# A change to a kernel

A Trainium2 kernel in raw Bass. Each change is traced through the code before it is run; then its result is given, and at the end why.

## The inputs

From the reference program:

~~~python
D_MODEL = 1024
BATCH = 1
SEQ = 512
DEPTH = 2
N_EVEN = (DEPTH + 1) // 2
N_ODD = DEPTH // 2
F32 = jnp.float32
NORM_EPS = 1e-6
D_FF = 2816
CONV_WIDTH = 4
LRU_WIDTH = D_MODEL // 2
LRU_BLOCKS = 8
LRU_BLOCK = LRU_WIDTH // LRU_BLOCKS
LRU_C = 8.0
RWKV_WIDTH = D_MODEL // 2
RWKV_HEADS = 8
RWKV_HEAD_DIM = RWKV_WIDTH // RWKV_HEADS
DECAY_RANK = 64
ICLR_RANK = 64
GATE_RANK = 128
RWKV_GN_EPS = 64e-5
SHIFT_WIDTH = 3 * RWKV_WIDTH + DECAY_RANK + ICLR_RANK + GATE_RANK
AB_IN = 2 * LRU_WIDTH + SHIFT_WIDTH
AB_MIX = LRU_WIDTH + RWKV_WIDTH
DN_HEADS = 8
DN_HEAD_DIM = 128
DN_WIDTH = DN_HEADS * DN_HEAD_DIM
DN_CHUNK = 64
C_IN = 4 * DN_WIDTH + 2 * DN_HEADS
kernel_name = 'hybrid_rglru_rwkv7_gdn_macaron'
~~~

The reference program's inputs, by name, type and shape:

~~~text
x: float32 [1, 512, 1024]
ffn_norm: float32 [2, 2, 1024]
ffn_w_gate: float32 [2, 2, 1024, 2816]
ffn_w_up: float32 [2, 2, 1024, 2816]
ffn_w_down: float32 [2, 2, 2816, 1024]
mix_norm: float32 [2, 1024]
final_norm: float32 [1024]
ab_w_in: float32 [1, 1024, 2816]
lru_conv_w: float32 [1, 4, 512]
lru_conv_b: float32 [1, 512]
lru_gate_a_w: float32 [1, 8, 64, 64]
lru_gate_a_b: float32 [1, 512]
lru_gate_x_w: float32 [1, 8, 64, 64]
lru_gate_x_b: float32 [1, 512]
lru_a_param: float32 [1, 512]
rwkv_mu: float32 [1, 1792]
rwkv_w0: float32 [1, 512]
rwkv_w2: float32 [1, 64, 512]
rwkv_a0: float32 [1, 512]
rwkv_a2: float32 [1, 64, 512]
rwkv_g2: float32 [1, 128, 512]
rwkv_k_k: float32 [1, 512]
rwkv_k_a: float32 [1, 512]
rwkv_r_k: float32 [1, 8, 64]
rwkv_ln_w: float32 [1, 512]
rwkv_ln_b: float32 [1, 512]
ab_w_out: float32 [1, 1024, 1024]
c_w_in: float32 [1, 1024, 4112]
dn_conv_w: float32 [1, 4, 3072]
dn_A_log: float32 [1, 8]
dn_dt_bias: float32 [1, 8]
dn_norm: float32 [1, 128]
c_w_out: float32 [1, 1024, 1024]
~~~

## The kernel

This version passes the check below. Parts that the changes do not touch are left out, as marked.

~~~python
from contextlib import ExitStack, contextmanager
import concourse.bass as bass
import numpy as np
from concourse import mybir
ALU = mybir.AluOpType
ACT = mybir.ActivationFunctionType
F32 = mybir.dt.float32
F32R = mybir.dt.float32r
P = 128
SEQ = 512
D_MODEL = 1024
D_FF = 2816
# ... lines 13 to 32 left out
for _name, _n in [
    ("ffn_norm", 4 * KB), ("mix_norm", 2 * KB), ("final_norm", KB),
    ("lru_conv_w", 16), ("lru_conv_b", 4), ("lru_gate_a_b", 4), ("lru_gate_x_b", 4), ("lru_a_param", 4),
    ("rwkv_mu", 14), ("rwkv_w0", 4), ("rwkv_a0", 4), ("rwkv_k_k", 4), ("rwkv_k_a", 4), ("rwkv_r_k", 4),
# ... lines 37 to 53 left out
class Steps:
    def __init__(self, eng, sem):
        self.eng, self.sem, self.base, self.n = eng, sem, 0, 0
    def inc(self, ins):
        ins.then_inc(self.sem, 1)
        self.n += 1
    def wait(self):
        self.eng.wait_ge(self.sem, self.base + self.n)
    def link(self, ins):
        self.inc(ins)
        self.wait()
# ... lines 65 to 69 left out
def layout(inputs):
# ... lines 71 to 76 left out
    packed = {
# ... lines 78 to 81 left out
        "rwkv_a0": cols(v["rwkv_a0"]), "rwkv_k_k": cols(v["rwkv_k_k"]), "rwkv_k_a": cols(v["rwkv_k_a"]),
# ... lines 83 to 106 left out
def hybrid_trunk_kernel(nc, x, params, const, w_gate, w_up, w_down, ab_in, ab_out, lru_a, lru_x,
# ... lines 108 to 132 left out
    with ExitStack() as ctx:
# ... lines 134 to 140 left out
        Q = 4 * SEQ
        X_AT = 0
        H_AT = X_AT + KB * SEQ
        ACT_AT = H_AT + 2 * KB * SEQ
# ... lines 145 to 170 left out
        def par(name, i=0):
            c = PARAMS[name][0] + i
            return PRM[:, c:c + 1]
# ... lines 174 to 199 left out
        XC, SIG = quad("XC", ACT_AT), quad("SIG", ACT_AT + Q)
        RG, IG = quad("RG", ACT_AT + 2 * Q), quad("IG", ACT_AT + 3 * Q)
        LA, LU = quad("LA", ACT_AT + 4 * Q), quad("LU", ACT_AT + 5 * Q)
        FACTORS = at("FACTORS", ACT_AT + 4 * Q, [P, 7, 4, SEQ])
        CUM, CPRE = quad("CUM", ACT_AT + 6 * Q), FACTORS[:, 0]
# ... lines 205 to 208 left out
        AL, KN, PINV = quad("AL", ACT_AT + 2 * Q), quad("KN", ACT_AT + 3 * Q), quad("PINV", ACT_AT + 5 * Q)
        T2, BV = quad("T2", ACT_AT + Q), quad("BV", ACT_AT + Q)
# ... lines 211 to 264 left out
        p_ready, low_ready, small_mm, low_read = sem("p_ready"), sem("low_ready"), sem("small_mm"), sem("low_read")
        cum_ready, exp_ready, kk_sq = sem("cum_ready"), sem("exp_ready"), sem("kk_sq")
# ... lines 267 to 352 left out
        after_ab = [
# ... lines 354 to 357 left out
            (ya_ready, 4), (ya_hi, 4), (ya_lo, 4), (z_kept, 14), (p_ready, 14), (low_ready, 2), (low_read, 8), (cum_ready, 2),
# ... lines 359 to 455 left out
        def _(pe):
# ... lines 457 to 572 left out
            def mix_out(phase, ready):
                n, c = norm_of[phase], base[phase] + AB_BLOCKS
                def rows_of(m, rows, wait):
                    more = (MORE_HI[:, m - 2], MORE_LO[:, m - 2]) if m in (2, 3) else None
                    unit(BANK[4 + m] if m < 4 else DOWN[m % 2], c + m, 0, (MIX_HI, MIX_LO), rows, rows[0] == 0, rows[-1] == KB - 1,
                         ready=ready if wait else None, at_col=rows[0], done=rows[-1] == KB - 1, weights=more)
# ... lines 579 to 590 left out
            for phase in plan:
# ... lines 592 to 609 left out
                if phase == "ab":
                    n, u0 = norm_of[phase], base[phase]
                    first_two(phase, (ab_bank(0), ab_bank(1)))
                    def aux_free(m):
                        if m in (4, 5):
                            pe.wait_ge(z_read, m - 1)
                        for name, first, count in ((gate_read, 0, 8), (low_read, 8, 8), (ss_max, 16, 4), (tr_read, 20, 4)):
# ... lines 617 to 623 left out
                    for t in range(2, AB_BLOCKS):
# ... lines 625 to 654 left out
                        if t == 20:
                            for b in range(4):
# ... lines 657 to 660 left out
                                pe.matmul(aux_bank(24 + b)[:, :], con("ones_half"), T2[:, b, :],
# ... lines 662 to 664 left out
                    def triangle_product(q, z):
# ... lines 666 to 673 left out
                        for r, a, c in four_ways:
                            cc = slice(c * CHUNK, (c + 1) * CHUNK)
                            mm = pe.matmul(head_block(4 * z + 2, a, c), AL[r, b, cc], CPRE[r, b, cc], start=True, stop=True)
# ... lines 677 to 684 left out
                    def back_product(q, z):
                        b = 2 * q + z
                        pe.wait_ge(mat_ready[z], 4 * q + 3)
                        for r, c in chunk_blocks():
                            cc = slice(c * CHUNK, (c + 1) * CHUNK)
                            mm = pe.matmul(BANK[4 * z + 2][r, cc], AL[r, b, cc], RF[r, b, cc], start=True, stop=True)
# ... lines 691 to 707 left out
                    for q in range(2):
# ... lines 709 to 717 left out
                        else:
# ... lines 719 to 722 left out
                            tokens_turned(4, AL, 0, upper=False, across=False)
# ... lines 724 to 772 left out
                    for c in range(NCHUNK):
# ... lines 774 to 781 left out
                        else:
                            pe.wait_ge(state_ready, c)
                            for b, r in heads_of:
                                mm = pe.matmul(scan_block(b, crossed(r) if b % 2 else r), CPRE[r, b, cc], SH[r, c, b, :], start=True, stop=True)
# ... lines 786 to 1086 left out
        def _(act):
# ... lines 1088 to 1176 left out
            for phase in plan:
# ... lines 1178 to 1227 left out
                if phase == "ab":
                    n, u0 = norm_of[phase], base[phase]
                    def sigmoids(k):
                        for b in range(4):
                            act.wait_ge(gate_mm, 4 * k + b + 1)
                            act.activation((RG, IG)[k][:, b, :], aux_bank(4 * k + b)[:, :], ACT.Sigmoid,
                                           bias=par(("lru_gate_a_b", "lru_gate_x_b")[k], b)).then_inc(gate_read, 1)
                    def decays(b):
                        for k in range(2):
                            m = 2 * b + k
                            act.wait_ge(small_mm, m + 1)
                            act.activation((SIG, AL)[k][:, b, :], aux_bank(8 + m)[:, :], ACT.Sigmoid,
                                           bias=par(("rwkv_w0", "rwkv_a0")[k], b)).then_inc(low_read, 1)
                    def conv_start(t):
                        act.wait_ge(z_read, t + 1)
                        act.activation(XC[:, t, :], PAD[:, t % 2, 3:3 + SEQ], ACT.Identity, scale=par("lru_conv_w", 12 + t),
                                       bias=par("lru_conv_b", t)).then_inc(conv_begun, 1)
                    for t in range(1, AB_BLOCKS):
# ... lines 1246 to 1264 left out
                        if t == 7:
# ... lines 1266 to 1269 left out
                            for b in range(4):
                                step.inc(act.activation(LA[:, b, :], RG[:, b, :], ACT.Exp, scale=LRU_NSCALE[:, b:b + 1]))
                            for b in range(4):
                                step.inc(act.activation(LU[:, b, :], RG[:, b, :], ACT.Tanh, scale=LRU_SCALE[:, b:b + 1]))
                        if t == 8:
# ... lines 1275 to 1277 left out
                            step.wait()
                            act.activation(CUM[:, :, :], LA[:, :, :], ACT.Square).then_inc(lru_sq, 1)
# ... lines 1280 to 1286 left out
                        if t == 10:
                            act.wait_ge(p_ready, 6)
                            for b in range(4):
                                act.activation(KKSQ[:, b, :], KF[:, b, :], ACT.Square, scale=par("rwkv_k_k", b)).then_inc(kk_sq, 1)
# ... lines 1291 to 1296 left out
                        if t == 14:
                            act.wait_ge(cum_ready, 1)
                            act.activation(PINV[:, :, :], CUM[:, :, :], ACT.Exp, scale=DECAY_C).then_inc(exp_ready, 1)
                        if t == 15:
                            act.wait_ge(exp_ready, 1)
                            act.wait_ge(cum_ready, 2)
                            act.activation(CUM[:, :, :], CUM[:, :, :], ACT.Exp, scale=-DECAY_C).then_inc(exp_ready, 1)
                            act.activation(CPRE[:, :, :], CPRE[:, :, :], ACT.Exp, scale=-DECAY_C).then_inc(exp_ready, 1)
# ... lines 1305 to 1326 left out
                if phase == "c":
# ... lines 1328 to 1331 left out
                    def piece():
                        g = next(pieces)
                        t, k = g // 4 - 1, g % 4
                        if k == 0 and 1 <= t < C_BLOCKS:
                            split_hi(u0 + t + 2, 0)
                        if k == 1 and 0 <= t < 24:
                            p, kind, s = t // 6, t % 6 // 2, t % 2
                            act.wait_ge(*c_z(t + 1))
                            if p >= 2:
                                act.wait_ge(*(c_qk_mm, c_out_mm, c_vtr_mm)[kind](2 * (p - 2) + s + 1))
                            act.activation(c_place(t)[:, :], PAD[:, t % 2, 3:3 + SEQ], ACT.Copy,
                                           scale=par("dn_conv_w", 72 + C_ORDER[t])).then_inc(c_tap.sem, 1)
                        u = t - 1
                        if k == 2 and 0 <= u < C_BLOCKS:
                            act.wait_ge(*(c_conv if u < 24 else c_z)(u + 1))
                            if u:
                                act.wait_ge(*c_silu(u))
                            act.activation(TANH[:, :], c_place(u)[:, :] if u < 24 else c_place(u), ACT.Tanh,
                                           scale=0.5).then_inc(c_tanh.sem, 1)
                        v = t - 2
                        if k == 3 and 24 <= v < 30:
                            if v == 24:
                                for s in range(2):
                                    act.wait_ge(*c_out_mm(4 + s + 1))
                            mixed_hi_copy(v - 24)
# ... lines 1357 to 1360 left out
                    def roots(p):
                        if p < 4:
                            act.wait_ge(*c_kn(p + 1))
                            step.inc(act.activation(LNK, KSS, ACT.Ln))
                        if p:
                            act.wait_ge(*c_ov(p))
                            step.inc(act.activation(RN, OV, ACT.Ln))
                        step.wait()
# ... lines 1369 to 1372 left out
                    def heads_back(p):
                        for s in range(2):
                            act.wait_ge(*c_ot_mm(2 * p + s + 1))
                            act.activation(O[:, 2 * p + s, :], banks(s)[2][:, :], ACT.Copy, scale=par("dn_norm")).then_inc(c_o.sem, 1)
# ... lines 1377 to 1535 left out
        def _(pool):
            def residual(n, i, j):
# ... lines 1538 to 1542 left out
                pool.tensor_tensor(ACC[:, :], ACC[:, :], US[:, j, :], ALU.add).then_inc(acc_ready[j], 1)
# ... lines 1544 to 1559 left out
            def triangle(q, z):
# ... lines 1561 to 1564 left out
                pool.tensor_tensor(w["TM"][:, :, :], w["TT"][:, :, :], half("ident"), ALU.subtract).then_inc(tm_ready[z], 1)
# ... lines 1566 to 1572 left out
            def branch_lo(b):
                pool.wait_ge(ya_hi, b + 1)
                pool.tensor_tensor(YA_LO[:, b, :], GG[:, b, :], YA_HI[:, b, :].bitcast(F32), ALU.subtract).then_inc(ya_lo, 1)
# ... lines 1576 to 1581 left out
            def stage(q, l):
# ... lines 1583 to 1588 left out
                pool.tensor_copy(STAGE[:, 0, :], (KF, AL)[q][:, l, :]).then_inc(staged, 1)
            step = Steps(pool, pool_step)
            clear(0)
            for phase in plan:
                if phase == "ab":
# ... lines 1594 to 1600 left out
                    fold(0, CPRE, 2)
# ... lines 1602 to 1611 left out
                    fold(1, CPRE, 2)
# ... lines 1613 to 1616 left out
                if phase == "c":
                    pool.wait_ge(unit_done, base[phase])
                    pool.memset(XTF_C[:, :, :], 0.0).then_inc(c_xtf_zero.sem, 1)
                    for p in range(HEADS // 2):
                        if p:
# ... lines 1622 to 1625 left out
                            pool.tensor_tensor(C_TM[:, :, :], C_TM[:, :, :], half("ident"), ALU.subtract).then_inc(c_tm.sem, 1)
# ... lines 1627 to 1651 left out
        def _(vec):
            def split_more(c, m, high, low):
                vec.wait_ge(hi_ready, c + m + 1)
                vec.tensor_tensor(low[:, m - 2, :], RAW[:, (c + m) % RING, 0:KB * P], high[:, m - 2, :].bitcast(F32),
                                  ALU.subtract).then_inc(lo_ready, 1)
            def split_lo(c, i):
                cols = units[c][1]
                vec.wait_ge(hi_ready, c + 4 * i + 1)
                vec.tensor_tensor(WS[:, 1, c % SPLIT, 0:cols], RAW[:, c % RING, 0:cols],
                                  WS[:, 0, c % SPLIT, 0:cols].bitcast(F32), ALU.subtract).then_inc(lo_ready, 1)
# ... lines 1662 to 1666 left out
            def residual_add(n, i, j, bank, factor, done):
                vec.wait_ge(unit_done, done)
                vec.scalar_tensor_tensor(X[:, 2 * i + j, :], bank[:, :], factor, X[:, 2 * i + j, :],
                                         ALU.mult, ALU.add).then_inc(x_ready[j], 1)
            def square_added(n, i, j):
# ... lines 1672 to 1676 left out
                vec.tensor_tensor(ACC[:, :], ACC[:, :], US[:, j, :], ALU.add).then_inc(acc_ready[j], 1)
            def residual_split(n, i, j, squares=False):
# ... lines 1679 to 1689 left out
                vec.tensor_tensor(H[:, 1, 2 * i + j, :], GS[:, j, :], H[:, 0, 2 * i + j, :].bitcast(F32),
                                  ALU.subtract).then_inc(h_ready[j], 1)
# ... lines 1692 to 1706 left out
            def product_lo(phase, i, j):
                q = ffn_index[phase] * (FB // 2) + i
                vec.wait_ge(ahi_ready[j], q + 1)
                vec.tensor_tensor(A[:, 1, 2 * i + j, :], US[:, j, :], A[:, 0, 2 * i + j, :].bitcast(F32),
                                  ALU.subtract).then_inc(act_ready[j], 1)
# ... lines 1712 to 1729 left out
            for i in range(KB // 2):
                for j in range(2):
                    w = norm_cols[0] + 2 * i + j
                    vec.wait_ge(hhi_ready[j], i + 1)
                    vec.scalar_tensor_tensor(H[:, 1, 2 * i + j, :], X[:, 2 * i + j, :], PRM[:, w:w + 1],
                                             H[:, 0, 2 * i + j, :].bitcast(F32), ALU.mult, ALU.subtract).then_inc(h_ready[j], 1)
# ... lines 1736 to 1746 left out
            for phase in plan:
                if base[phase]:
                    vec.wait_ge(sum_hi, norm_of[phase])
                    vec.tensor_tensor(SUM_LO[:, :], ACC[:, :], SUM_HI[:, :].bitcast(F32), ALU.subtract).then_inc(sum_lo, 1)
# ... lines 1751 to 1753 left out
                if phase.startswith("ffn"):
# ... lines 1755 to 1776 left out
                            up(i, j, base[phase])
                    for j in range(2):
                        up(FB // 2 - 1, j, base[phase] + 4 * (FB // 2 - 1))
                    with vec.Fori(0, KB // 2 - 1) as i:
                        for j in range(2):
                            down(i, j)
                    if phase == before_ab:
                        mu = PARAMS["rwkv_mu"][0]
                        step.inc(vec.tensor_scalar(KEEP[:, :], PRM[:, mu:mu + 14], -1.0, 1.0, ALU.mult, ALU.add))
                        S = [SMALL[:, k, :] for k in range(16)]
                        vec.wait_ge(sp_act, 1)
                        step.link(vec.tensor_scalar(S[2], S[1], 1.0, None, ALU.add))
                        vec.sem_inc(sp_vec, 1)
                        step.link(vec.tensor_scalar(S[4], S[2], 1.0, None, ALU.subtract))
                        step.link(vec.tensor_scalar(S[5], S[4], 0.0, None, ALU.is_equal))
                        step.link(vec.tensor_tensor(S[4], S[4], S[5], ALU.add))
                        step.link(vec.reciprocal(S[6], S[4]))
                        vec.wait_ge(sp_act, 2)
                        step.link(vec.tensor_tensor(S[7], S[3], S[5], ALU.add))
                        step.link(vec.tensor_tensor(S[7], S[7], S[1], ALU.mult))
                        step.link(vec.tensor_tensor(S[7], S[7], S[6], ALU.mult))
                        ap = PRM[:, PARAMS["lru_a_param"][0]:PARAMS["lru_a_param"][0] + 4]
                        step.link(vec.tensor_scalar(S[8], ap, -1.0, 0.0, ALU.mult, ALU.max))
                        step.link(vec.tensor_tensor(S[7], S[7], S[8], ALU.add))
                        step.link(vec.tensor_scalar(LRU_SCALE, S[7], 8.0, None, ALU.mult))
                        vec.tensor_scalar(LRU_NSCALE, S[7], -8.0, None, ALU.mult).then_inc(sp_vec, 1)
                    for j in range(2):
                        down(KB // 2 - 1, j)
                if phase == "ab":
                    n, u0 = norm_of[phase], base[phase]
                    vec.wait_ge(h_ready[1], KB // 2 * (n + 1))
                    vec.wait_ge(sum_ready, n + 1)
                    vec.memset(PAD[:, :, 0:3], 0.0).then_inc(pad_zero, 1)
                    vec.wait_ge(pad_zero, 1)
                    def z_block(t):
                        if t >= 20:
                            vec.wait_ge(silu_done, t - 19)
                        vec.wait_ge(unit_done, u0 + t + 1)
                        vec.tensor_tensor(PAD[:, t % 2, 3:3 + SEQ], ab_bank(t)[:, :], RSTD[:, :], ALU.mult).then_inc(z_read, 1)
                    def conv(t):
                        pad, dst = PAD[:, t % 2, :], XC[:, t, :]
                        vec.wait_ge(conv_begun, t + 1)
                        for k in (2, 1, 0):
                            ins = vec.scalar_tensor_tensor(dst, pad[:, k:k + SEQ], par("lru_conv_w", 4 * k + t), dst,
                                                           ALU.mult, ALU.add)
                            if k:
                                step.link(ins)
                        ins.then_inc(conv_ready, 1)
                        vec.wait_ge(conv_ready, t + 1)
                    def shift(t):
                        dst = ab_place(t)
                        vec.wait_ge(z_kept, t - 3)
                        vec.scalar_tensor_tensor(dst, PAD[:, t % 2, 2:2 + SEQ], par("rwkv_mu", ab_mix(t)), dst,
                                                 ALU.mult, ALU.add).then_inc(p_ready, 1)
                        vec.wait_ge(p_ready, t - 3)
                    def scan_branch(b):
                        step.link(vec.tensor_tensor_scan(XC[:, b, :], LA[:, b, :], IG[:, b, :], 0.0, ALU.mult, ALU.add))
                    def cumulate(b):
                        vec.wait_ge(low_read, 2 * b + 1)
                        step.inc(vec.tensor_tensor_scan(CUM[:, b, :], CST[:, NCONST - SEQ:NCONST], SIG[:, b, :], 0.0,
                                                        ALU.mult, ALU.add))
                    split_lo(u0 + 3, 0)
                    z_block(0)
                    z_block(1)
                    for t in range(4):
                        split_lo(u0 + t + 4, 0)
                        conv(t)
                        z_block(t + 2)
                    for t in (4, 5):
                        shift(t)
                    def bonus(b):
                        vec.wait_ge(bon_mm, b + 1)
                        vec.tensor_tensor(BV[:, b, :], aux_bank(24 + b)[:, :], VF[:, b, :], ALU.mult).then_inc(bv_ready, 1)
                    for t in range(6, AB_BLOCKS):
                        if t == AB_BLOCKS - 1:
                            for b in range(4):
                                bonus(b)
                        z_block(t)
                        if t < AB_BLOCKS - 2:
                            split_lo(u0 + t + 2, 0)
                        if t < 18:
                            shift(t)
                        if t == 9:
                            vec.wait_ge(lru_sq, 1)
                            vec.scalar_tensor_tensor(flat(LU), flat(CUM), 1.0, flat(LU), ALU.add, ALU.mult).then_inc(lru_u2, 1)
                            vec.wait_ge(gate_read, 8)
                            step.link(vec.tensor_tensor(IG[:, :, :], IG[:, :, :], XC[:, :, :], ALU.mult))
                        if t == 10:
                            vec.wait_ge(lru_root, 1)
                            step.link(vec.tensor_tensor(IG[:, :, :], IG[:, :, :], LU[:, :, :], ALU.mult))
                            scan_branch(0)
                            scan_branch(1)
                        if t == 11:
                            scan_branch(2)
                            scan_branch(3)
                            cumulate(0)
                            cumulate(1)
                        if t == 12:
                            for b in range(4):
                                vec.wait_ge(norm_sum_mm, b + 1)
                                vec.tensor_scalar(KN[:, b, :], aux_bank(16 + b)[:, :], 1e-24, None, ALU.max).then_inc(ss_max, 1)
                        if t == 13:
                            cumulate(2)
# ... lines 1880 to 1885 stand in the diff
                            vec.wait_ge(inv_norm_ready, 1)
                            for b in range(4):
                                step.inc(vec.scalar_tensor_tensor(KN[:, b, :], KF[:, b, :], par("rwkv_k_k", b), KN[:, b, :],
                                                                  ALU.mult, ALU.mult))
# ... lines 1890 to 1899 stand in the diff
                            vec.tensor_tensor(CPRE[:, :, :], CPRE[:, :, :], KN[:, :, :], ALU.mult).then_inc(fm_ready, 1)
                        if t == 18:
                            step.link(vec.scalar_tensor_tensor(flat(KF), flat(T2), 1.0, flat(KF), ALU.add, ALU.mult))
                        if t == 19:
                            for b in range(4):
                                vec.scalar_tensor_tensor(T2[:, b, :], RF[:, b, :], par("rwkv_r_k", b), KF[:, b, :],
                                                         ALU.mult, ALU.mult).then_inc(bon_in, 1)
                            vec.tensor_tensor(AL[:, :, :], AL[:, :, :], PINV[:, :, :], ALU.mult).then_inc(fm_ready, 1)
                        if t == 20:
                            step.link(vec.tensor_copy(PEND[:, :, :], CUM[:, :, :].rearrange("p b (c k) -> p b c k", k=CHUNK)[:, :, :, CHUNK - 1]))
                            vec.wait_ge(bon_in, 4)
                            for src, factor in ((RF, CUM), (KF, PINV)):
                                vec.tensor_tensor(src[:, :, :], src[:, :, :], factor[:, :, :], ALU.mult).then_inc(fm_ready, 1)
                    def masked(q, z, k):
                        dst, mask = ((INV[z]["TT"], "strict"), (TKM[z], "strict"), (MKM[z], "upper"))[k]
                        vec.wait_ge(mat_mm[z], 3 * q + (k + 3) // 2)
                        if k and q:
                            vec.wait_ge(token_mm[z], q)
                        vec.tensor_tensor(by_head(dst), two_banks(4 * z + 2, upper=k == 2), mask_by_head(mask),
                                          ALU.mult).then_inc(mat_ready[z], 1)
                    def masked_back(q, z):
                        b = 2 * q + z
                        vec.wait_ge(mat_mm[z], 3 * q + 3)
                        vec.scalar_tensor_tensor(MBT[:, b, :].rearrange("p (t c) -> p t c", c=CHUNK),
                                                 BANK[4 * z + 2][:, :].rearrange("p (t c) -> p t c", c=CHUNK), -1.0,
                                                 half("upper"), ALU.mult, ALU.mult).then_inc(mat_ready[z], 1)
                    def first_turn(q, z):
                        vec.wait_ge(xt1_ready[z], q + 1)
                        turned(z, "XX", "XT").then_inc(x1_turned[z], 1)
                    masked(0, 0, 0)
                    masked(0, 1, 0)
                    vec.wait_ge(silu_done, 4)
                    for q in range(2):
                        if q == 0:
                            masked(q, 0, 1)
                        first_turn(q, 0)
                        if q:
                            masked(q, 0, 1)
                        masked(q, 0, 2)
                        level_masked(q, 0, 0)
                        first_turn(q, 1)
                        masked(q, 1, 1)
                        masked(q, 1, 2)
                        level_masked(q, 1, 0)
                        masked_back(q, 0)
                        level_masked(q, 0, 1)
                        masked_back(q, 1)
                        level_masked(q, 1, 1)
                        for l in range(2, 5):
                            level_masked(q, 0, l)
                            if l == 4 and q == 0:
                                masked(1, 0, 0)
                            level_masked(q, 1, l)
                        if q == 0:
                            masked(1, 1, 0)
                    for s in range(2):
                        vec.wait_ge(xx_read[s], 10)
                        vec.wait_ge(token_read[s], 4)
                    for c in range(NCHUNK):
                        if c:
                            g = GT[:, :, c * CHUNK:(c + 1) * CHUNK]
                            vec.wait_ge(predict_mm, c)
                            vec.tensor_tensor(by_pair(g), by_pair(g), scan_banks(), ALU.add).then_inc(predict_added, 1)
                        if c < NCHUNK - 1:
                            kept = BANK[2][:, 0:4 * CHUNK].rearrange("p (b v) -> p b v", v=CHUNK)
                            if c:
                                step.link(vec.tensor_tensor(SDEC[:, :, :], SH[:, c, :, :],
                                                            PEND[:, :, c - 1].unsqueeze(2).to_broadcast([P, 4, CHUNK]), ALU.mult))
                                vec.wait_ge(state_mm, 2 * c + 1)
                                vec.tensor_tensor(SDEC[:, :, :], SDEC[:, :, :], kept, ALU.add).then_inc(kept_read, 1)
                            else:
                                vec.wait_ge(state_mm, 1)
                                vec.tensor_copy(SDEC[:, :, :], kept).then_inc(kept_read, 1)
                            vec.wait_ge(kept_read, c + 1)
                            vec.wait_ge(state_mm, 2 * c + 2)
                            vec.tensor_tensor(SH[:, c + 1, :, :], SDEC[:, :, :],
                                              BANK[3][:, 0:4 * CHUNK].rearrange("p (b v) -> p b v", v=CHUNK),
                                              ALU.subtract).then_inc(state_ready, 1)
                            vec.wait_ge(state_ready, c + 1)
                    for b in range(4):
                        vec.wait_ge(out_mm, b + 1)
                        vec.tensor_tensor(YF[:, b, :], BANK[4 + b][:, :], YI[:, b, :], ALU.add).then_inc(out_read, 1)
                    for b in range(4):
                        vec.wait_ge(mean_mm, b + 1)
                        vec.wait_ge(out_read, b + 1)
                        vec.scalar_tensor_tensor(DF[:, b, :], BANK[b][:, :], -1.0 / CHUNK, YF[:, b, :],
                                                 ALU.mult, ALU.add).then_inc(dev_ready, 1)
# ... lines 1987 to 1990 left out
                    def mixed_rest(b):
                        vec.wait_ge(mixed_hi, b + 1)
                        vec.tensor_tensor(YB_LO[:, b, :], YF[:, b, :], YB_HI[:, b, :].bitcast(F32),
                                          ALU.subtract).then_inc(mixed_lo, 1)
                    vec.wait_ge(decay_ready, 1)
                    for b in range(4):
                        step.link(vec.tensor_tensor(DF[:, b, :], DF[:, b, :], TMPQ[:, b, :], ALU.mult))
                        step.link(vec.scalar_tensor_tensor(DF[:, b, :], DF[:, b, :], par("rwkv_ln_w", b), BV[:, b, :], ALU.mult, ALU.add))
                        vec.wait_ge(g_mm, b + 1)
                        vec.scalar_tensor_tensor(YF[:, b, :], DF[:, b, :], par("rwkv_ln_b", b), BANK[b][:, :],
                                                 ALU.add, ALU.mult).then_inc(mixed_ready, 1)
# ... lines 2002 to 2007 left out
                if phase == "c":
# ... lines 2009 to 2014 left out
                    vec.tensor_tensor(CTS[:, 1, :, :], CT[:, :, :], CTS[:, 0, :, :].bitcast(F32), ALU.subtract).then_inc(c_tail_lo.sem, 1)
                    def tail():
                        vec.wait_ge(*c_tail_mm(2))
                        for k in range(2):
                            step.inc(vec.tensor_copy(TL[:, 10 + k], BANK[7][:, 0:64].rearrange("p (t k h) -> p t k h", t=TT, k=2)[:, :, k, :]))
                        step.wait()
                        vec.sem_inc(tail_scaled.sem, 1)
                        db = PARAMS["dn_dt_bias"][0]
                        vec.tensor_tensor(TL[:, 4], TL[:, 11], PRM[:, db:db + HEADS].unsqueeze(1).to_broadcast([P, TT, HEADS]),
                                          ALU.add).then_inc(tail_scaled.sem, 1)
                        vec.wait_ge(*al_act(1))
                        step.link(vec.tensor_scalar(TL[:, 7], TL[:, 6], 1.0, None, ALU.add))
                        vec.sem_inc(al_vec.sem, 1)
                        step.link(vec.tensor_scalar(TL[:, 12], TL[:, 7], 1.0, None, ALU.subtract))
                        step.link(vec.tensor_scalar(TL[:, 13], TL[:, 12], 0.0, None, ALU.is_equal))
                        step.link(vec.tensor_tensor(TL[:, 12], TL[:, 12], TL[:, 13], ALU.add))
                        step.link(vec.reciprocal(TL[:, 14], TL[:, 12]))
                        vec.wait_ge(*al_act(3))
                        step.link(vec.tensor_tensor(TL[:, 15], TL[:, 8], TL[:, 13], ALU.add))
# ... lines 2034 to 2037 left out
                        step.link(vec.tensor_tensor(TL[:, 15], TL[:, 15], TL[:, 16], ALU.add))
# ... lines 2039 to 2046 left out
                    def mixed_rest(h):
                        vec.wait_ge(*c_hi(h + 1))
                        vec.tensor_tensor(C_LO[:, h, :], O[:, h, :], C_HI[:, h, :].bitcast(F32), ALU.subtract).then_inc(c_lo.sem, 1)
                    def piece():
                        g = next(pieces)
                        t, k = g // 4 - 1, g % 4
                        pad = PAD[:, t % 2, :]
                        dst = KQV[t // 6 % 2][t % 6 // 2][t % 2] if 0 <= t < 24 else None
                        if k == 0 and 0 <= t < C_BLOCKS:
                            vec.wait_ge(unit_done, u0 + t + 1)
                            vec.tensor_tensor(pad[:, 3:3 + SEQ] if t < 24 else GATE_C[:, t % 4, :], c_bank(t)[:, :], RSTD[:, :],
                                              ALU.mult).then_inc(c_z.sem, 1)
                        if k == 0 and 0 <= t - 27 < 6:
                            mixed_rest(t - 27)
                        if k == 1 and 1 <= t < C_BLOCKS:
                            split_lo(u0 + t + 2, 0)
                        if k == 2 and dst is not None:
                            vec.wait_ge(*c_z(t + 1))
                            vec.wait_ge(*c_tap(t + 1))
                            for r in (2, 1):
                                step.wait()
                                step.inc(vec.scalar_tensor_tensor(dst[:, :], pad[:, r:r + SEQ], par("dn_conv_w", 24 * r + C_ORDER[t]),
                                                                  dst[:, :], ALU.mult, ALU.add))
                        if k == 2 and 0 <= t - 26 < 6:
                            gate(t - 26)
                        if k == 3 and dst is not None:
                            step.wait()
                            vec.scalar_tensor_tensor(dst[:, :], pad[:, 0:SEQ], par("dn_conv_w", C_ORDER[t]), dst[:, :],
                                                     ALU.mult, ALU.add).then_inc(c_conv.sem, 1)
                        u = t - 1
                        if k == 3 and 0 <= u < C_BLOCKS:
                            x_ = KQV[u // 6 % 2][u % 6 // 2][u % 2][:, :] if u < 24 else GATE_C[:, u % 4, :]
                            vec.wait_ge(*c_tanh(u + 1))
                            vec.scalar_tensor_tensor(x_, TANH[:, :], 1.0, x_, ALU.add, ALU.mult).then_inc(c_silu.sem, 1)
                    def banks(s):
                        return BANK[2 + 3 * s:5 + 3 * s]
                    def key_norms(p):
                        if p:
                            vec.wait_ge(*c_sqk(p))
                        vec.wait_ge(*c_ksq(2 * p + 2))
                        step.link(vec.tensor_scalar(KSS, KEY_SUMS, 4 * EPS, None, ALU.add))
                        step.link(vec.reciprocal(BR2[p % 2], KSS))
                        vec.wait_ge(*beta_ready(1))
                        vec.tensor_tensor(BR2[p % 2], BR2[p % 2], BETA[:, :, 2 * p:2 * p + 2].rearrange("p t s -> p s t"),
                                          ALU.mult).then_inc(c_kn.sem, 1)
                    def query_norms(p):
                        vec.wait_ge(*c_qsq(2 * p + 2))
                        vec.tensor_scalar(QN[p % 2], QUERY_SUMS, 4 * EPS, P * EPS, ALU.add, ALU.mult).then_inc(c_qn.sem, 1)
                    def out_sums(p):
                        for s in range(2):
                            vec.wait_ge(*c_osq(2 * p + s + 1))
                        if p:
                            vec.wait_ge(*c_rn(p))
                        vec.wait_ge(*c_qn(p + 1))
                        vec.scalar_tensor_tensor(OV, OSS, 1.0 / P, QN[p % 2], ALU.mult, ALU.add).then_inc(c_ov.sem, 1)
                    def heads_scaled(p):
                        vec.wait_ge(*c_rn(p + 1))
                        for s in range(2):
                            vec.tensor_tensor(CS[s]["OTOK"][:, :, :], quarters(banks(s)[0][:, :]), token_cols(RN[:, s, :]),
                                              ALU.mult).then_inc(c_otok.sem, 1)
                    def turn_crossed():
                        same, other = slice(0, HALF_BANK), slice(HALF_BANK, SEQ)
                        vec.transpose(flat(C_XT)[:, same], flat(C_XX)[:, same])
                        for r in (slice(0, CHUNK), slice(CHUNK, P)):
                            ins = vec.transpose(flat(C_XT)[crossed(r), other], flat(C_XX)[r, other])
                        ins.then_inc(c_xt.sem, 1)
                    def turn(dst, src):
                        return vec.transpose(flat(dst), flat(src))
                    def decay_differences(p):
                        for s in range(2):
                            h = 2 * p + s
                            vec.wait_ge(*c_row_mm(2 * p + s + 1))
                            if p:
                                vec.wait_ge(*c_att(2 * (p - 1) + s + 1))
                            for j in range(TT):
                                ins = vec.scalar_tensor_tensor(CS[s]["DT"][:, j, :], banks(s)[2][:, j * P:(j + 1) * P],
                                                               GSUM[:, j, h:h + 1], con("future"), ALU.subtract, ALU.min)
                            ins.then_inc(c_dd.sem, 1)
                    def core(p):
                        K, QQ, V = KQV[p % 2]
                        cols = [slice(j * P, (j + 1) * P) for j in range(TT)]
                        if p:
                            out_sums(p - 1)
                        piece()
                        vec.wait_ge(*c_kn(p + 1))
                        for s in range(2):
                            b0, b1, b2 = banks(s)
                            vec.wait_ge(*c_dexp(2 * p + s + 1))
                            vec.wait_ge(*c_kk_mm(2 * p + s + 1))
                            for j, c in enumerate(cols):
                                ins = vec.scalar_tensor_tensor(CS[s]["TT"][:, j, :], b1[:, c], BR2[p % 2][:, s, j:j + 1],
                                                               CS[s]["DT"][:, j, :], ALU.mult, ALU.mult)
                            ins.then_inc(c_tt.sem, 1)
                        piece()
                        if p:
                            piece()
                        else:
                            vec.wait_ge(*c_tth(4))
                            vec.tensor_tensor(C_TM[:, :, :], C_TTH[:, :, :], half("strict"), ALU.mult).then_inc(c_tm.sem, 1)
                            vec.wait_ge(*c_tm(1))
                            vec.tensor_tensor(C_TM[:, :, :], C_TM[:, :, :], half("ident"), ALU.subtract).then_inc(c_tm.sem, 1)
                        vec.wait_ge(*c_tm(2 * p + 2))
# ... lines 2149 to 2155 stand in the diff
                        def query_decays():
                            for s in range(2):
                                vec.wait_ge(*c_qk_mm(2 * p + s + 1))
                                if p:
                                    vec.wait_ge(*c_ot_mm(2 * p - 1 + s))
                                vec.tensor_tensor(CS[s]["ATT"][:, :, :], quarters(banks(s)[2][:, :]), CS[s]["DT"][:, :, :],
                                                  ALU.mult).then_inc(c_att.sem, 1)
                        def query_scaled(s):
                            vec.wait_ge(*c_erow(2 * p + s + 1))
                            vec.wait_ge(*c_qsq(2 * p + s + 1))
                            vec.tensor_tensor(QQ[s][:, :], QQ[s][:, :], O[:, 2 * p + s, :], ALU.mult).then_inc(c_qe.sem, 1)
                        u_bank = banks(0)[1]
                        for l in range(5):
# ... lines 2169 to 2176 stand in the diff
                                query_decays()
                            piece()
                            if l in (3, 4):
                                query_scaled(l - 3)
                            piece()
                            if l < 4:
                                vec.wait_ge(*c_xx(5 * p + l + 1))
                                turn_crossed()
                        if p < 3:
                            decay_differences(p + 1)
                        piece()
                        piece()
                        piece()
                        piece()
                        for s in range(2):
                            b0, b1, b2 = banks(s)
                            h = 2 * p + s
                            vec.wait_ge(*c_mt_mm(2 * p + s + 1))
                            for k in range(2):
                                ins = vec.scalar_tensor_tensor(CS[s]["MT"][:, k, :], con("ident"), CD[:, k + 1, h:h + 1], b2[:, cols[k]],
                                                               ALU.mult, ALU.subtract)
                            ins.then_inc(c_mt.sem, 1)
                            vec.wait_ge(*c_qw_mm(2 * p + s + 1))
                            vec.wait_ge(*c_qe(2 * p + s + 1))
                            vec.tensor_tensor(QQ[s][:, P:SEQ], QQ[s][:, P:SEQ], b1[:, 0:3 * P], ALU.subtract).then_inc(c_qw.sem, 1)
                        piece()
                        for k in range(2):
                            for s in range(2):
                                b0, b1, b2 = banks(s)
                                vec.wait_ge(*c_n(2 * p + s + 1))
                                vec.wait_ge(*c_scan_mm(4 * p + 2 * k + s + 1))
                                vec.tensor_tensor(CS[s]["NS"][:, k + 1, :], CS[s]["NS"][:, k + 1, :], b2[:, cols[2 + k]],
                                                  ALU.add).then_inc(c_state.sem, 1)
                            piece()
                        if p < 3:
                            key_norms(p + 1)
                        piece()
                    for g in range(32):
                        piece()
                        if g == 11:
                            vec.wait_ge(*c_tail_mm(1))
                            vec.tensor_tensor(TF[0:2 * HEADS, :], BANK[5][0:2 * HEADS, :], RSTD[0:2 * HEADS, :],
                                              ALU.mult).then_inc(tf_ready.sem, 1)
                        if g == 18:
                            tail()
                        if g == 29:
                            vec.wait_ge(*gcum_mm(1))
                            vec.tensor_copy(GSUM, BANK[7][:, 128:160].rearrange("p (t h) -> p t h", t=TT)).then_inc(gtok_ready.sem, 1)
                            vec.tensor_copy(TL[:, 19], BANK[7][:, 192:224].rearrange("p (t h) -> p t h", t=TT)).then_inc(gtok_ready.sem, 1)
                            vec.wait_ge(*gtok_ready(2))
                            vec.tensor_tensor(TL[:, 18], TL[:, 19], GSUM, ALU.subtract).then_inc(gtok_ready.sem, 1)
                    decay_differences(0)
                    key_norms(0)
                    vec.wait_ge(*c_decays(1))
                    for p in range(HEADS // 2):
                        core(p)
                    piece()
                    out_sums(3)
                    for g in range(3):
                        piece()
                    heads_scaled(3)
                    piece()
                    split_more(u0 + C_BLOCKS, 2, MORE_C_HI, MORE_C_LO)
                    for g in range(3):
                        piece()
                    split_more(u0 + C_BLOCKS, 3, MORE_C_HI, MORE_C_LO)
                    for h in (6, 7):
                        gate(h)
                    for h in (6, 7):
                        mixed_rest(h)
                    vec.wait_ge(*c_lo(HEADS))
                    vec.sem_inc(mixer_done[phase], 1)
                if phase in ("ab", "c"):
                    c0 = base[phase] + (AB_BLOCKS if phase == "ab" else C_BLOCKS)
                    vec.wait_ge(acc_clear, norm_of[phase] + 2)
                    for m in range(KB):
                        bank = BANK[(0, 1, 3, 6)[m]] if phase == "c" and m < 4 else BANK[4 + m] if phase == "ab" and m < 4 else DOWN[m % 2]
# ... lines 2254 to 2267 left out
            vec.tensor_tensor(LAST_SUM, LAST_ROOT, BANK[7][:, 0:TT], ALU.add).then_inc(sums_added, 1)
# ... lines 2269 to 2289 left out
~~~

## The check

Each version is built for the chip and then run in the instruction-level simulator with its race detector on. The run must end, and the outputs must be finite and agree with the reference within bounds. A version can fail by a data race, a semaphore race, a deadlock, NaN or inf, wrong values, a read of memory that it has not written, or a refusal by the build. The simulator fills memory that was never written with NaN and refuses most reads of bytes that still belong to an earlier tile.

## Change 1, to the kernel above

~~~diff
--- before.py
+++ after.py
@@ -1880,6 +1880,10 @@
                             cumulate(3)
                             step.wait()
                             vec.sem_inc(cum_ready, 1)
+                            for b in range(4):
+                                vec.wait_ge(low_read, 2 * b + 2)
+                                step.inc(vec.tensor_scalar(T2[:, b, :], AL[:, b, :], -1.0, par("rwkv_k_a", b), ALU.add, ALU.mult))
+                            step.wait()
                         if t == 14:
                             vec.tensor_tensor(CPRE[:, :, :], CUM[:, :, :], SIG[:, :, :], ALU.subtract).then_inc(cum_ready, 1)
                         if t == 15:
@@ -1890,10 +1894,6 @@
                             step.wait()
                         if t == 16:
                             vec.wait_ge(cum_ready, 2)
-                            for b in range(4):
-                                vec.wait_ge(low_read, 2 * b + 2)
-                                step.inc(vec.tensor_scalar(T2[:, b, :], AL[:, b, :], -1.0, par("rwkv_k_a", b), ALU.add, ALU.mult))
-                            step.wait()
                             step.link(vec.tensor_tensor(AL[:, :, :], AL[:, :, :], KN[:, :, :], ALU.mult))
                         if t == 17:
                             vec.wait_ge(exp_ready, 3)
@@ -2149,7 +2149,8 @@
                         vec.tensor_tensor(C_XT[:, :, :], C_TM[:, :, :], half("minus1"), ALU.mult).then_inc(c_xt1.sem, 1)
                         vec.wait_ge(*c_xt1(p + 1))
                         turn(C_XX, C_XT).then_inc(c_x1.sem, 1)
-                        piece()
+                        for k in range(1 if p else 2):
+                            piece()
                         if p:
                             heads_scaled(p - 1)
                         query_norms(p)
@@ -2169,8 +2170,8 @@
                             vec.wait_ge(*c_u_mm(5 * p + l + 1))
                             if l == 0:
                                 vec.tensor_tensor(C_IU[:, :, :], halves(u_bank[:, :]), half("minus2"), ALU.mult).then_inc(c_iu.sem, 1)
-                                for k in range(2 if p else 3):
-                                    piece()
+                                piece()
+                                piece()
                             else:
                                 vec.tensor_tensor(by_head(C_IU), two_banks(2), minus_by_head(2 << l), ALU.mult).then_inc(c_iu.sem, 1)
                             if l == 1:
~~~

### Trace

1. Hunks in order.
   - Hunk 1 (t == 13) adds four `tensor_scalar` writes of `T2[:, b, :]` from `AL`, each behind `low_read` 2b+2, then `step.wait()`.
   - Hunk 2 (t == 16) removes the same block; the `AL * KN` product stays.
   - Hunk 3 (`core(p)`, phase c) calls `piece()` twice for p = 0, once otherwise, after `turn(C_XX, C_XT)`.
   - Hunk 4 (l == 0) makes the count two for every p, where p = 0 had three.

2. Inputs of the moved block: are they ready at t = 13? `decays(b)` writes `SIG` for k = 0 and `AL` for k = 1, each with `low_read` +1. For b = 0 the wait is 2, for b = 1 it is 4, for b = 3 it is 8. Value 8 is posted by the last `AL` sigmoid, so all of `AL` is written before its read. `cumulate(3)` already waited for 7. The eighth increment needs `small_mm` 8; the PE lines that post it are left out, so its position is not judged. In ACT's printed code the two sigmoids of `decays(3)` are adjacent. The printed lines show no cycle.

3. Where does `T2` live? `XC, SIG = quad("XC", ACT_AT), quad("SIG", ACT_AT + Q)` and `T2, BV = quad("T2", ACT_AT + Q), quad("BV", ACT_AT + Q)`. With SEQ = 512, Q = 2048 elements, and T2 and SIG start at the same ACT_AT + 2048. Block b of one covers block b of the other. The question becomes who still reads SIG after t = 13.

4. Vector trace, new order.
   - t = 11: `cumulate(0)` and `(1)` read SIG blocks 0 and 1.
   - t = 13: `cumulate(2)` and `(3)` read blocks 2 and 3; `step.wait()` completes all scans and `cum_ready` becomes 1.
   - t = 13, added: T2 blocks 0, 1, 2, 3 are written over SIG blocks 0 to 3, then awaited.
   - t = 14: `vec.tensor_tensor(CPRE[:, :, :], CUM[:, :, :], SIG[:, :, :], ALU.subtract)` reads the SIG bytes.
   No printed line restores SIG between t = 13 and t = 14; ACT's sigmoids for it were already counted by `low_read`. The t = 14 subtraction therefore reads `(AL - 1) * k_a`. In the old order this read came first, with T2 written at t = 16 behind `cum_ready` 2.

5. Is this a race instead? The cumulate reads are complete at `step.wait()` before the first T2 write. Each sigmoid write of SIG block b precedes `low_read` 2b+2. The T2 writes are complete at the added `step.wait()` before t = 14. The Trainium skill says that VectorE's DRAIN does not make a same-engine read-after-write safe; here the semaphore waits cover it. ACT's t = 14 exponential reads CUM, not SIG, and both streams only read CUM there. The accesses are ordered, so the overlap gives defined but wrong data.

6. Value carried on. Previously CPRE = CUM - SIG, the running sum without the current token. Now CPRE = CUM - (AL - 1)·k_a. ACT applies `Exp` with `scale=-DECAY_C` at t = 15, and at t = 17 the result is multiplied by KN into the factor. `triangle_product` uses `AL` with `CPRE`, and the scan uses `CPRE[r, b, cc]` against `SH`. Every token is affected, not an edge case. For example, with AL = 0.5, k_a = 1 and SIG = 0.5, the exponent argument changes by 1.0 times DECAY_C. For ordinary parameters the sigmoids are bounded and the shift is modest; nothing forces inf or NaN, and the bytes were written.

7. Does the rest of T2's use hold? At t = 16, `AL * KN` follows the awaited T2 reads of AL and the awaited KN writes at t = 15. At t = 18, T2 is added into KF as before. T2 itself is correct; only SIG's last reader is harmed.

8. Phase c, p = 0: calls after the turn were 1 and then 3; now they are 2 and then 2, total 4. For p = 1..3 the counts stay 1 and 2. Pieces before `core(0)` are g = 0..31; its first two are 32 and 33. After the turn come 34 and now 35, formerly run after `query_norms(0)` and the first `C_IU`. Piece 35 has t = 7, k = 3: `step.wait()`, the last tap into `KQV[1][0][1]`, then u = 6 waits `c_tanh(7)`. Could ACT depend on the delayed `c_qn` or `c_iu` before its piece 34? ACT's order in its core is left out, so that stays undecided. The destination belongs to the other KQV set, separate from pair 0's queries, and the total keeps later piece numbers unchanged.

9. Ranking: the certain fault is the overwrite of SIG by T2 one trip before CPRE reads it, in the ab phase, on every schedule. It is fully ordered and finite, and corrupts the RWKV removal-key factor in all chunks. The undecided piece placement is only a possible stall. The forecast is that the run ends with outputs outside the bounds.

Verdict before the run: it gives wrong values (chance of passing: 3 in 100).

### Result

The version read memory that it had not written, or went out of bounds.

~~~text
RuntimeError: Attempt to read data for sbuf tensor SIG_63 (id: 20) accessed memory that's potentially conflicting with
  - T2_78 (line 140, 
~~~

## Trying a fix

Trace step 4 found this fault. The message's SIG_63 is the tensor read by the t == 14 subtraction, and T2_78 the later tensor on its bytes; the text is cut after "line 140,". T2 must be written only after that read has completed, so `cum_ready` 2 must come first.

~~~diff
--- before.py
+++ after.py
@@ -1881,10 +1881,11 @@
                             step.wait()
                             vec.sem_inc(cum_ready, 1)
+                        if t == 14:
+                            vec.tensor_tensor(CPRE[:, :, :], CUM[:, :, :], SIG[:, :, :], ALU.subtract).then_inc(cum_ready, 1)
+                            vec.wait_ge(cum_ready, 2)
                             for b in range(4):
                                 vec.wait_ge(low_read, 2 * b + 2)
                                 step.inc(vec.tensor_scalar(T2[:, b, :], AL[:, b, :], -1.0, par("rwkv_k_a", b), ALU.add, ALU.mult))
                             step.wait()
-                        if t == 14:
-                            vec.tensor_tensor(CPRE[:, :, :], CUM[:, :, :], SIG[:, :, :], ALU.subtract).then_inc(cum_ready, 1)
                         if t == 15:
                             vec.wait_ge(inv_norm_ready, 1)
~~~

The subtraction is the last printed reader of SIG, and its own increment brings `cum_ready` to 2, so the T2 writes start after it and the wait cannot block on another engine. T2 still runs two trips earlier than t == 16, before AL is multiplied. No count changes. The remaining risk is the moved `piece()` for p = 0, which the first fault hid and whose partners in ACT and PE are left out; a stall there seems unlikely. Chance of passing: 87 in 100.

The patched version passed the check.

The pass confirms that the refusal came from `T2` being written before the t == 14 subtraction had read `SIG`, and the patch cures it; the patched version was not run on a chip. It keeps the move in part: the `T2` block runs at t == 14, one trip later than change 1 had it. The `cum_ready` 2 wait left at t == 16 is now redundant. The moved `piece()` for p = 0 passed along with it but was not tested alone.

## Why change 1 failed

The deciding rule is the check's own: it "refuses most reads of bytes that still belong to an earlier tile". Before the change, the t == 14 subtraction posted `cum_ready`, and the `T2` block stood at t == 16 behind `vec.wait_ge(cum_ready, 2)`, so the last `SIG` read had completed.

A chip would be harmed too (not run). By the code the writes are complete before the subtraction, so `CPRE` would be formed from `(AL - 1) * k_a` in place of the decay sigmoid.

The trace in hindsight. Steps 3 and 4 found the cause. The false steps, as forecasts of the check, are 5 and 9. Step 6's remark that "the bytes were written" is true, but it rules out only a read of unwritten memory and not this refusal. Step 5 ends "the overlap gives defined but wrong data", and step 9 forecasts a run that ends. They assumed that a read through `SIG` of bytes last written through `T2` is an ordinary read. The two separate `quad` calls with one offset show two tensors, and the stated check refuses such a read. The refusal comes at the read, before any output is compared.

The values in step 6 stand only for a chip, and its size estimate decided nothing. Step 7 says that `T2` is added into `KF`; the t == 18 line multiplies `KF` by `T2` plus one, on which nothing turned. Step 8 left piece 35's place open as a possible stall; the patched version keeps the new piece counts in `core(p)` and passed, so no stall arises there in the simulator.

To carry over. When a write is moved earlier into a buffer that shares its address with another name, list the reads still to come through the old name that no new write through that name precedes. In this simulator most such reads are refused as a conflict of tensors, even when semaphores order every access and the values would be finite.
